# A change to a kernel

A Trainium2 kernel in Tile. Each change is traced through the code before it is run; then its result is given, and at the end why.

## The inputs

From the reference program:

~~~python
D_MODEL = 1024
BATCH = 1
SEQ = 256
DEPTH = 2
GRID_W = 64
CTX_LEN = 256
N_MIXERS = 2
D_FF = 4 * D_MODEL
CONV_WIDTH = 31
CONV_DIM = D_MODEL
MLSTM_INNER = 2 * D_MODEL
MLSTM_HEADS = 4
MLSTM_HEAD_DIM = MLSTM_INNER // MLSTM_HEADS
QKV_CONV_WIDTH = 5
CHUNK = 128
N_A = (DEPTH + 1) // 2
N_B = DEPTH // 2
ALPHA = (2 * DEPTH) ** 0.25
BETA = (8 * DEPTH) ** -0.25
LN_EPS = 1e-5
kernel_name = 'hybrid_conformer_mlstm_dit_block'
_drawn_inputs = setup_inputs
def setup_inputs(seed: int = 0) -> dict:
    key = jax.random.key(seed)
    ks = iter(jax.random.split(key, 48))
    def nrm(shape, scale):
        return jax.random.normal(next(ks), shape, jnp.float32) * scale
    D, E, H = D_MODEL, MLSTM_INNER, MLSTM_HEADS
    i_bias = nrm((N_B, 2, H), 0.1)
    f_bias = jnp.linspace(3.0, 6.0, H)[None, None, :] + nrm((N_B, 2, H), 0.1)
    b_gate = jnp.concatenate([i_bias[:, 0], f_bias[:, 0], i_bias[:, 1], f_bias[:, 1]], axis=-1)
    return {
        'x': nrm((BATCH, SEQ, D), 1.0),
        'c': nrm((BATCH, D), 1.0),
        'ctx': nrm((BATCH, CTX_LEN, D), 1.0),
        'c_ctx': nrm((D,), 1.0),
        'ada_w': nrm((DEPTH, D, 6 * D), 0.5 * D ** -0.5),
        'ada_b': nrm((DEPTH, 6 * D), 0.02),
        'ln1_g': 1.0 + nrm((DEPTH, D), 0.05),
        'ln1_b': nrm((DEPTH, D), 0.02),
        'ln2_g': 1.0 + nrm((DEPTH, D), 0.05),
        'ln2_b': nrm((DEPTH, D), 0.02),
        'mlp_w1': nrm((DEPTH, D, D_FF), D ** -0.5),
        'mlp_w2': nrm((DEPTH, D_FF, D), BETA * D_FF ** -0.5),
        'conv_w_pw1': nrm((N_A, D, 2 * CONV_DIM), D ** -0.5),
        'conv_b_pw1': nrm((N_A, 2 * CONV_DIM), 0.02),
        'conv_w_dw': nrm((N_A, CONV_WIDTH, CONV_DIM), CONV_WIDTH ** -0.5),
        'conv_b_dw': nrm((N_A, CONV_DIM), 0.02),
        'conv_ln_g': 1.0 + nrm((N_A, CONV_DIM), 0.05),
        'conv_ln_b': nrm((N_A, CONV_DIM), 0.02),
        'conv_w_pw2': nrm((N_A, CONV_DIM, D), BETA * CONV_DIM ** -0.5),
        'conv_b_pw2': nrm((N_A, D), 0.02),
        'ml_w_up': nrm((N_B, D, 2 * E), D ** -0.5),
        'ml_w_conv': nrm((N_B, QKV_CONV_WIDTH, E), QKV_CONV_WIDTH ** -0.5),
        'ml_b_conv': nrm((N_B, E), 0.02),
        'ml_w_q': nrm((N_B, E, E), E ** -0.5),
        'ml_w_k': nrm((N_B, E, E), E ** -0.5),
        'ml_w_v': nrm((N_B, E, E), E ** -0.5),
        'ml_w_gate': nrm((N_B, 3 * E, 4 * H), (3 * E) ** -0.5),
        'ml_b_gate': b_gate,
        'ml_w_o': nrm((N_B, E, 2 * E), E ** -0.5),
        'ml_b_o': nrm((N_B, 2 * E), 0.02),
        'ml_gn_g': 1.0 + nrm((N_B, E), 0.05),
        'ml_skip': 1.0 + nrm((N_B, E), 0.05),
        'ml_w_down': nrm((N_B, E, D), BETA * E ** -0.5),
    }
def setup_inputs(seed=0):
    import zlib
    import numpy as np
    out = dict(_drawn_inputs(seed))
    spreads = {}
    factors = {'ada_b': 3.146,
     'conv_b_pw1': 8.0,
     'conv_b_dw': 8.0,
     'conv_ln_g': 8.0,
     'conv_ln_b': 22.548,
     'conv_b_pw2': 8.0,
     'ml_b_conv': 8.0,
     'ml_b_o': 25.839,
     'ml_gn_g': 28.757,
     'ml_skip': 27.235}
    for name, (base, spread) in spreads.items():
        noise = np.random.default_rng([zlib.crc32(name.encode()), seed]).standard_normal(out[name].shape)
        drawn = base * np.exp(spread * noise) if base else spread * noise
        out[name] = __import__('jax').numpy.asarray(drawn.astype(out[name].dtype))
    for name, factor in factors.items():
        out[name] = (out[name] * factor).astype(out[name].dtype)
    return out
~~~

## The kernel

This version passes the check below. Parts that the changes do not touch are left out, as marked.

~~~python
from contextlib import ExitStack, nullcontext
import concourse.bass as bass
import concourse.tile as tile
from concourse import mybir
from concourse.masks import make_identity, make_lower_triangular, make_upper_triangular
from concourse._compat import with_exitstack
F32 = mybir.dt.float32
F32R = mybir.dt.float32r
I32 = mybir.dt.int32
AF = mybir.ActivationFunctionType
ALU = mybir.AluOpType
P = 128
D = 1024
DT = D // P
E = 2048
ET = E // P
# ... lines 17 to 20 left out
DH = E // H
NTAP = 31
L = 128
# ... lines 24 to 28 left out
class Z:
# ... lines 30 to 37 left out
    apsum = 'mm'
    nu2 = 3
    dpsum = 'mm'
# ... lines 41 to 59 left out
def hybrid_kernel(ctx: ExitStack, tc: tile.TileContext, xT, vecs_d, taps_d, bdw_d, ada0_w, ada_w, adaT_w, adaU_w, wg_d, pw1a, pw1, pw2, w1_0, w2_0,
                  w1_1, w2_1, up_x, up_z, wv, wo, bo_d, wk, wq, wqT, wdown, rows_d, out):
    nc = tc.nc
    PSUM = bass.MemoryType.PSUM
    con = ctx.enter_context(tc.tile_pool(name="con", bufs=1))
# ... lines 65 to 68 left out
    dp = ctx.enter_context(tc.tile_pool(name="dp", bufs=1, space=bass.MemoryType.DRAM))
# ... lines 70 to 73 left out
    def tmp(tag, dt=F32):
        return tp.tile([P, T], dt, tag=tag, name=nm(tag), bufs={"E": 4, "S": 2, "L": 2, "F": 1}[tag])
# ... lines 76 to 80 left out
    def psum(tag="mm"):
        return pp.tile([P, 512], F32, tag=tag, name=nm(tag), bufs={"mm": 3, "ln": 2, "fl": 1, "cv": 2}[tag])
# ... lines 83 to 102 left out
    et = tmp("E")
# ... lines 104 to 108 left out
    ones_r = con.tile([P, P], F32R, name="ones")
    ones = ones_r.bitcast(F32)
# ... lines 111 to 114 left out
    nc.vector.memset(inv_c, 1.0 / D)
# ... lines 116 to 122 left out
    def split(hi, lo, src):
        c = nc.scalar.copy(hi, src)
        lastsub[0] = nc.vector.tensor_tensor(lo, src, hi.bitcast(F32), op=ALU.subtract).ins
        return c.ins
    lastsub = [None]
    anchors = []
    def split_w(src, make=None):
        n = src.shape[-1]
        if make is not None:
            his, los = [], []
            for i in range(0, n, T):
                his.append(make(F32R))
                los.append(make(F32R))
                split(his[-1], los[-1], src[:, i:i + T])
# ... lines 137 to 139 left out
        anchors.append(split(hi, lo, src))
# ... lines 141 to 152 left out
        nc.tensor.matmul(ps, wh, xl, start=False, stop=False)
        lastmm[0] = nc.tensor.matmul(ps, wl, xh, start=False, stop=stop).ins
    lastmm = [None]
    def wide(ps, w, r, start, stop):
        n = r[0][0].shape[-1] // 2
        seq = [(0, kt) for kt in range(4)] + [(1, kt) for kt in range(8)] + [(0, kt) for kt in range(4, 8)]
        for i, (low, kt) in enumerate(seq):
# ... lines 160 to 165 left out
        for kt in range(8):
# ... lines 167 to 172 left out
    def joined(ps):
        n = ps.shape[-1] // 2
        t = tmp("E")
# ... lines 176 to 179 left out
        nc.tensor.matmul(ps, xh, wh, start=start, stop=False)
        nc.tensor.matmul(ps, xl, wh, start=False, stop=False)
        return nc.tensor.matmul(ps, xh, wl, start=False, stop=stop).ins
    def kcol(w, kt):
        if isinstance(w[0], list):
# ... lines 185 to 189 left out
    def gemm_steps(w_ap, groups, rhs, n, epi, ko=0, pre=None, spare={}, ahead=False):
        if isinstance(rhs, dict):
            parts = [(LO, rhs[0]), (HI, rhs[1])]
        else:
            parts = [(slice(0, n), rhs)]
        kh_n = len(parts[0][1]) // 8
        groups = list(groups)
# ... lines 197 to 204 left out
        todo = [(g, kh, m) for gi, g in enumerate(groups) for kh in range(kh_n) for m in (0, 1) if 2 * gi + m >= ko]
# ... lines 206 to 208 left out
        if ko:
            ws, pss = [], []
            for m in range(ko):
# ... lines 212 to 217 left out
                pss.append(psum("mm" if m < 3 else "cv")[:, :n])
# ... lines 219 to 227 left out
        for gi, g in enumerate(groups):
# ... lines 229 to 231 left out
            pss = {m: psum(spare.get(2 * gi + m, "mm"))[:, :n] for m in ms}
            for kh in range(kh_n):
                for m in ms:
                    w = weights(*todo.pop(0))
                    for sl, r in parts:
# ... lines 237 to 249 left out
    def gemm2_steps(w_ap, groups, rhs, order, epi, keep, ko=0, pre=None, again=None, two=None):
# ... lines 251 to 259 left out
        for i, (s, sl) in enumerate(order):
            r = [(h_[:, sl], l_[:, sl]) for h_, l_ in rhs] if not isinstance(rhs, dict) else rhs[s]
            k0 = ko if i == 0 else 0
            if k0:
                if two:
                    pss = [two[m // 2][:, HALVES[m % 2][1]] for m in range(k0)]
                else:
                    pss = [psum("mm" if m < 3 else "cv")[:, :C] for m in range(k0)]
# ... lines 268 to 283 left out
    cs = con.tile([P, DT, 48], F32, name="cs")
    nc.vector.memset(cs, 0.0)
    ada = [con.tile([P, 48, 2], F32, name=f"ada{l}") for l in range(2)]
    mark_unit = [None]
    def ada_mm(ps, blocks, v=0, first=True, last=True, kts=range(DT)):
        for kt in kts:
            j = kt % 4
            a = mark_unit[0] = nc.tensor.matmul(ps[32 * j:32 * j + 32], cs[:, kt, 14 - 2 * v:46 - 2 * v], blocks[kt],
# ... lines 292 to 294 left out
    def ada_fold(sb, n, nu=1, tag="fl"):
# ... lines 296 to 302 left out
    def ada_load(l, u, make=None, halves=(0, 1)):
        ts = []
        for half in halves:
            if make is None:
                raw = raw_load(ada_w[l, u, half])
                ts += [raw[:, i * 512:(i + 1) * 512] for i in range(4)]
            else:
                for i in range(4):
                    t = make()
                    nc.sync.dma_start(t, ada_w[l, u, half, :, i * 512:(i + 1) * 512])
                    ts.append(t)
        return ts
    class Ada:
        def __init__(self, l, u0, nu):
            self.l, self.u0, self.nu, self.n = l, u0, nu, 0
        def mm(self, blocks=None, kts=range(DT)):
            n = self.n
            if n == 0 and 0 in kts:
                self.ps = psum("fl")
            ada_mm(self.ps, blocks or ada_load(self.l, self.u0 + n), n, n == 0, n == self.nu - 1, kts)
            if DT - 1 not in kts:
                return
            self.n += 1
            if self.n == self.nu:
                self.sb = tmp("F")
                if self is ada_s2:
                    nc.scalar.copy(self.sb, self.ps)
                else:
                    nc.vector.tensor_copy(self.sb, self.ps)
        def end(self):
            nu, o = self.nu, _OFF[f"ada_b{self.l}"][0] + 4 * self.u0
            tr = ada_fold(self.sb, 512, nu)
            nc.vector.tensor_tensor(
                ada[self.l][:, 4 * self.u0:4 * (self.u0 + nu), :].rearrange("p (v b) s -> p b v s", b=4),
# ... lines 337 to 381 stand in the diff
    def comb(l, gname, bname, sc, sh, streams=(0, 1)):
        ca = con.tile([P, 2, DT], F32, name=nm("ca"))
        cb = con.tile([P, 2, DT], F32, name=nm("cb"))
        for s in streams:
            nc.vector.scalar_tensor_tensor(ca[:, s, :], ad(l, s, sc), 1.0, VA(gname), op0=ALU.add, op1=ALU.mult)
            nc.vector.scalar_tensor_tensor(cb[:, s, :], ad(l, s, sc), 1.0, VA(bname), op0=ALU.add, op1=ALU.mult)
            nc.vector.tensor_tensor(cb[:, s, :], cb[:, s, :], ad(l, s, sh), op=ALU.add)
        return ca, cb
    def alpha_cols(gname, bname):
        t = con.tile([P, 2, DT], F32, name=nm("al"))
        with tc.issue_after(lastsub[0]):
            nc.vector.tensor_scalar(t[:, 0, :], VA(gname), ALPHA, None, op0=ALU.mult)
            nc.vector.tensor_scalar(t[:, 1, :], VA(bname), ALPHA, None, op0=ALU.mult)
        return t
    LO, HI = slice(0, C), slice(C, T)
    HALVES = [(0, LO), (1, HI)]
    class Norm:
        def __init__(self, n, bufs):
            self.n, self.ts, self.i = n, [], 0
            self.acc, self.k, self.s2 = bufs
        def add(self, t):
            if t is self.ts[0]:
                d_ = con.tile([P, 1], F32, name=nm("warm"))
                nc.scalar.activation(d_, eps, AF.Sqrt)
            elif t is self.ts[1]:
                nc.vector.tensor_tensor(self.acc, self.ts[0], t, op=ALU.add)
            else:
                nc.vector.tensor_tensor(self.acc, self.acc, t, op=ALU.add)
        def mean(self):
            kp = psum("ln")[:, :self.n]
            nc.tensor.matmul(kp, inv_h, self.acc, start=True, stop=True)
# ... lines 413 to 423 left out
        def shift(self, t):
# ... lines 425 to 428 left out
            else:
                sq = tmp(self.square)[:, :n]
                nc.scalar.activation(sq, t, AF.Square)
                nc.vector.tensor_tensor(self.s2, self.s2, sq, op=ALU.add)
            if self.i == 5:
                nc.vector.tensor_tensor(self.acc, self.ts[4], t, op=ALU.add)
            elif self.i > 5:
                nc.vector.tensor_tensor(self.acc, self.acc, t, op=ALU.add)
            self.i += 1
        def finish(self):
# ... lines 439 to 442 left out
            with tc.issue_after(a.ins):
                for b in range(nb):
                    nc.tensor.matmul(ps[:, b:b + 1], self.acc[:, b * P:(b + 1) * P], inv_c, start=True, stop=True)
# ... lines 446 to 474 left out
    def affine_half(hi, lo, src, s, ca, cb, f):
        t = tmp("S")[:, :C]
# ... lines 477 to 482 left out
    def affine_split(hi, lo, src, ca, cb, f, shared=False, after=None):
        t = tmp("S")
# ... lines 485 to 495 left out
        lastlo.append(nc.vector.tensor_tensor(lo, t, hi.bitcast(F32), op=ALU.subtract).ins)
# ... lines 497 to 503 left out
    ps0 = [psum("cv" if m == 3 else "mm") for m in range(KO0)]
# ... lines 505 to 508 left out
    def start0(f):
# ... lines 510 to 512 left out
        loads = [(raw, ada0_w[f]), (wr[:, :KO0 * P], pw1a[f]), (t, xT[f * P:(f + 1) * P, :])]
        if f == 0:
            loads += [(bdw[:, 0:C], taps_d)]
        for d_, s_ in loads:
# ... lines 517 to 520 left out
        ps = psum("fl")[:, :2 * P]
# ... lines 522 to 551 left out
    F0, G1, G2 = [tab[:, i * L:(i + 1) * L] for i in range(3)]
    WCS = padp.tile([P, 2, L], F32, name="WCS")
    HCS = padp.tile([P, 4, 2, C], F32, name="HCS")
    def sines(t_, tz, sq_, keep=lambda o: o, mid=None, last=None):
        keep(nc.vector.tensor_scalar(tz, t_, 1.0 / L, MAGIC, op0=ALU.mult, op1=ALU.add))
        keep(nc.vector.tensor_scalar(tz, tz, MAGIC, -float(L), op0=ALU.subtract, op1=ALU.mult))
        keep(nc.vector.tensor_tensor(t_, t_, tz, op=ALU.add))
        keep(nc.vector.scalar_tensor_tensor(tz, t_, -1.0, t_, op0=ALU.mult, op1=ALU.max))
        keep(nc.vector.tensor_scalar(t_, tz, -1.0, L / 4, op0=ALU.mult, op1=ALU.add))
        keep(nc.vector.tensor_tensor(sq_, t_, t_, op=ALU.mult))
# ... lines 562 to 568 left out
        return keep(nc.vector.scalar_tensor_tensor(t_, tz, SIN[0], t_, op0=ALU.add, op1=ALU.mult))
    def taps(banks):
        for i in range(2):
            for g_, ps in enumerate(banks):
# ... lines 573 to 579 left out
    bdw = padp.tile([P, D], F32, name="bdw")
# ... lines 581 to 589 left out
    def silu():
        for i in range(2):
            keep(nc.vector.tensor_tensor(cs[:, :, 14 + i], sgc[:, i * DT:(i + 1) * DT], cc[:, i * DT:(i + 1) * DT],
# ... lines 593 to 644 left out
    later = tc.high_priority(-100)
# ... lines 646 to 665 left out
    nc.vector.tensor_scalar(G1, jj, fp, ph1, op0=ALU.mult, op1=ALU.add)
# ... lines 667 to 675 left out
    split(FH, FL, F0)
    mc = padp.tile([P, 3], F32, name="mc")
    for i_, c_ in enumerate((31.5, 95.5)):
# ... lines 679 to 685 left out
    ge32, ge96, lt32 = [masked(n_, i_) for i_, n_ in enumerate(("ge32", "ge96", "lt32"))]
    F96 = [FH[0:96, :], FL[0:96, :]]
    WIN = [[(F96, 0)], [(ge32, 0), (lt32, 1)], [(ge96, 0), (F96, 1)], [(ge32, 1)]]
    with tc.issue_after(lastload[0]):
        nc.sync.dma_start(bdw, bdw_d.broadcast_to([P, D]))
# ... lines 691 to 702 left out
    def wgq_load():
        g = len(wqs)
        kt, n = (0, 4, 8, 13)[g], (4, 4, 5, 3)[g]
        blocks = []
        for k in range(n):
            ts = [tmp("E") if k == n - 1 and g > 1 else U() for _ in range(4)]
            for i, t in enumerate(ts):
# ... lines 710 to 712 left out
    def wgq_group(g):
        if g == 0:
            wqs_ps.append(psum("fl"))
        for kt, blocks in wqs[g]:
            for i, b in enumerate(blocks):
# ... lines 718 to 721 left out
    def wgq_copy():
        wqs_ps.append(tmp("F"))
        nc.scalar.copy(wqs_ps[1], wqs_ps[0])
    def wgq_last():
        qsb = wqs_ps[1]
        qtr = psum("fl")
# ... lines 728 to 731 left out
    def rows_tile():
        return xp.tile([P, 2, D], F32, tag="res", name=nm("res"), bufs=1)
    A = padp.tile([P, 4, D], F32, name="A")
    a_dr = [dp.tile([P, 4, 2 * P], F32, name=f"a_dr{h}") for h in range(2)]
# ... lines 736 to 738 left out
    def pw1_epi(m, ps):
        f, gate = m // 2, m % 2 == 0
        if gate:
            sg = tmp("E")
# ... lines 743 to 758 left out
    def a_split(h):
        for t in range(2):
            split(*[a_[t][:, 0:2 * P] for a_ in a_parts(h)], A[:, t, h * 512:h * 512 + 2 * P])
    def vturn3(f, a):
        h, m = divmod(f, 4)
# ... lines 764 to 775 left out
    def turn(f, a):
# ... lines 777 to 780 left out
        for t in range(2):
            split(*[a_[t][:, sl] for a_ in a_parts(f // 4)], tr[:, t * P:(t + 1) * P])
        nc.scalar.copy(A[:, 2:4, f * P:(f + 1) * P], tr[:, 2 * P:4 * P].rearrange("p (b c) -> p b c", b=2))
        if f == 3:
            with tc.issue_after(mark["tr"]):
                ada_g1.mm(first, range(4, 8))
# ... lines 787 to 795 left out
    def fwd(h, tt, xfs):
        sl = slice(h * 512, (h + 1) * 512)
        ps_[tt] = [], list(xfs[::-1])
        a = None
        for b in (0, 1) if tt > 1 and h == 0 else (1, 0):
            if tt < 2:
                w_ = [(fm[k], a_parts(h)[q][t]) for k, q in ((0, 0), (1, 0), (0, 1)) for fm, t in WIN[2 * tt + b]]
                for i, (fm, t) in enumerate(w_):
# ... lines 804 to 816 left out
    def products(h, tt):
        done, todo = ps_[tt]
        xf3 = todo.pop(0).rearrange("p (g c) -> p g c", g=2)
        p1, p2 = [F() if h == 0 or tt % 2 else tmp("E") for _ in range(2)]
        nc.vector.tensor_tensor(p1.rearrange("p (g c) -> p g c", g=2), xf3, HCS[:, 2 * h:2 * h + 2, 0, :], op=ALU.mult)
        mark["pr", tt] = nc.vector.tensor_tensor(p2.rearrange("p (g c) -> p g c", g=2), xf3, HCS[:, 2 * h:2 * h + 2, 1, :], op=ALU.mult).ins
        done.insert(0, (p1, p2))
    def back(h, tt, o):
        sl = slice(h * 512, (h + 1) * 512)
        for i in (0, 1) if h else (1, 0):
            g_ = (G1, G2)[i]
# ... lines 828 to 875 left out
    def pw1_next(m, ps):
        while turns:
            turns.pop(0)()
        if m == 3:
            first.extend(ada_load(0, 4))
            with tc.issue_after(lastmm[0]):
                ada_g1.mm(first, range(4))
        if m == 1:
            for i in range(2):
                with tc.issue_after(mark["gate"]):
                    nc.scalar.dma_start(c_dr[i].rearrange("(k p) -> p k", p=P), cs[:, :, 14 + i])
# ... lines 887 to 892 left out
        if m == 11:
            rest.extend(ada_load(0, 6, halves=(1,)))
            with tc.issue_after(lastmm[0]):
                ada_s2.mm(half + rest, range(4))
# ... lines 897 to 907 left out
        if m == 4:
            blocks = ada_load(0, 5)
            with tc.issue_after(lastmm[0]):
                ada_g1.mm(blocks)
# ... lines 912 to 915 left out
        if m == 8:
            for i, tag in enumerate("SLSL"):
                half.append(tmp(tag))
                with tc.issue_after(lastload[0]):
                    nc.sync.dma_start(half[i], ada_w[0, 6, 0, :, i * 512:(i + 1) * 512])
        if m == 10:
            pw2_raw.extend(raw_load(pw2[g, 0]) for g in range(2))
    c_dr = dp.tile([2, D], F32, name="c_dr")
    def c_rows(dst):
        for k in range(4):
            mark["rows"] = nc.sync.dma_start(dst[k // 2][k % 2], c_dr[k // 2:k // 2 + 1, k % 2 * 512:k % 2 * 512 + 512].broadcast_to([P, 512])).ins
    def row_sum(l, col, s, half, w, dump):
        o = ada[l][:, col, s:s + 1]
        nc.vector.tensor_tensor_reduce(dump, w, crow[s][half], 1.0, o if half else V(f"ada_b{l}", col),
                                       op0=ALU.mult, op1=ALU.add, accum_out=o)
    crow, unit9 = [], []
    def unit9_step(k):
        if k % 2 == 0:
            with tc.issue_after(mark["rows"]):
                raw = raw_load(adaU_w[k // 2])
            unit9[:] = [tmp("E")] + [raw[:, i * 512:(i + 1) * 512] for i in range(4)]
        for i in range(2):
            n = k % 2 * 2 + i
            for s_ in range(2):
                row_sum(0, 36 + k, s_, i, unit9[n + 1], unit9[n + s_])
    def fill_end():
        ada_mm(ada_s2.ps, second, 1, False, True, range(4, 8))
        ada_s2.sb = tmp("F")
        nc.scalar.copy(ada_s2.sb, ada_s2.ps)
    first, half, rest = [], [], []
# ... lines 946 to 968 left out
    with tc.issue_after(mark["fwd", 2]):
        ada_mm(ada_s2.ps, half + rest, 0, False, False, range(4, 8))
# ... lines 971 to 973 left out
    def silu(s):
        apply_norm(s, 0)
        for f in range(DT):
# ... lines 977 to 986 left out
            y = tmp("S")[:, LO]
# ... lines 988 to 990 left out
            cast = split(t[:, LO], t[:, HI], y)
# ... lines 992 to 1011 left out
    HD = maker(hp, "hid", 2 * DT)
# ... lines 1013 to 1043 left out
    for i, _ in enumerate(gemm2_steps(pw2, range(4), sact, HALVES, pw2_epi, HD, ko=4, pre=pre2, two=lead2)):
# ... lines 1045 to 1048 left out
    def mlp(w1, w2, uu, res, n, g2, feed, hmake, after, each1=None, each=None, keep=None, pre=None):
        def part(c):
            hid = {}
            def e1(m, ps, s=None, sl=slice(0, n)):
                r, q = tmp("E")[:, :ps.shape[-1]], tmp("E")[:, :ps.shape[-1]]
# ... lines 1054 to 1061 left out
                split(hid[m][0][:, sl], hid[m][1][:, sl], q)
                if each1:
                    each1(c, m, s)
            groups = range(4 * c, 4 * c + 4)
            if keep and c == 0:
                gemm2(w1, groups[:3], uu, HALVES, e1, keep, ko=3)
                gemm(w1, groups[3:], uu, n, lambda m, ps: e1(m + 6, ps))
            else:
                gemm(w1, groups, uu, n, e1, ko=0 if c else 3 + Z.pre4 if pre else 3, pre=pre if c == 0 else None)
            after(c)
            def e2(m, ps, s=None, sl=slice(0, n)):
                for s_, g, sl_ in g2:
                    if s is None or s == s_:
                        p_ = ps if s is not None else ps[:, sl_]
                        nc.vector.scalar_tensor_tensor(res[m][:, sl_], p_, g[:, m:m + 1], res[m][:, sl_],
                                                       op0=ALU.mult, op1=ALU.add)
                if c == 3:
                    feed(m, s)
                if each:
                    each(c, m, s)
            hs = [hid[i] for i in range(8)]
            if keep and c == 3:
                gemm2(w2[c], range(4), hs, HALVES[::-1], e2, keep, again=AGAIN)
            else:
                gemm(w2[c], range(4), hs, n, e2, ko=Z.kw2)
        for c in range(4):
            part(c)
    al = alpha_cols("ln1_g0", "ln1_b0")
    def after0(c):
# ... lines 1091 to 1097 stand in the diff
    Norm.square = "S"
    with tc.issue_after(loaded[0]):
        c_rows(crow)
    def each1(c, m, s):
        if c == 0 and uside:
            for _ in range(Z.nu2):
                next(uside[0], None)
        if c == 0 and m > 2:
            for _ in range(1 if m < 6 else 3):
                ada_g2.step()
        if c in (1, 2):
            ada_n1.step()
    def each0(c, m, s):
        if c < 3:
            (ada_g2 if c == 0 and m < 4 else ada_n1).step()
    lns = norm_pair(maker(hp, "ln", 3))
    cab1, u1, sides = [], {}, []
    AGAIN = [4, 5, 6, 7, 0, 1, 2, 3]
    def feed0(m, s):
        sl = HALVES[s][1]
        lns[s].feed(x[m][:, sl])
        if len(lns[s].ts) == DT:
            lns[s].finish()
            if not cab1:
                cab1.extend(comb(1, "ln2_g0", "ln2_b0", "sc1", "sh1"))
            if s == 1:
                sides.append(u1_half(s))
        if s == 0 and sides:
            for _ in range(2):
# ... lines 1127 to 1142 left out
    v_dr = [dp.tile([P, 4, DH], F32, name=f"v_dr{h}") for h in range(H)]
    zs_dr = [dp.tile([P, 8, C], F32, name=f"zs_dr{h}") for h in range(H)]
    xc_dr = [dp.tile([P, 4, T], F32, name=f"xc_dr{m}") for m in range(4)]
    xl_dr = [dp.tile([P, 8, C], F32, name=f"xl_dr{m}") for m in range(2)]
    def z_epi(m, ps):
        sg = tmp("E")
# ... lines 1149 to 1151 left out
    for i, _ in enumerate(gemm_steps(up_z, range(8), [[t[:, HI] for t in u1[f]] for f in range(DT)], C, z_epi, ko=3,
# ... lines 1153 to 1157 left out
    r_dr = dp.tile([P, 2, D], F32, name="r_dr")
    vr = rows_tile().rearrange("p a (b m j) -> p a b m j", m=DT, j=32)
    for f in range(0, DT, 2):
        t = tmp("S")
# ... lines 1162 to 1171 left out
    def x_epi(m, ps):
# ... lines 1173 to 1182 left out
        acc, sg = tmp("E"), tmp("E")
        nc.scalar.activation(s2_(acc), pad[:, :, 0:C], AF.Identity, scale=V("w_conv", m * QTAP), bias=V("b_conv", m))
        for k in range(1, QTAP):
            nc.vector.scalar_tensor_tensor(s2_(acc), pad[:, :, k:k + C], V("w_conv", m * QTAP + k), s2_(acc),
                                           op0=ALU.mult, op1=ALU.add)
        nc.scalar.activation(sg, acc, AF.Silu)
        nc.scalar.dma_start(xc_dr[m // 4][:, m % 4, :], sg)
        sk = tmp("E")
# ... lines 1191 to 1232 left out
    def xc_load(m0):
        rx = raw_load(xc_dr[m0 // 4].rearrange("p b c -> p (b c)"))
        make = U if m0 < 12 else XC
        for j in range(4):
            ts = make(F32R), make(F32R)
            for s, sl in HALVES:
                split(ts[s][:, LO], ts[s][:, HI], rx[:, j * T + sl.start:j * T + sl.stop])
            xcs.append(ts)
    vstep = 0
    for _ in gemm_steps(wv, range(8), xm, T, v_epi):
# ... lines 1243 to 1251 left out
        if vstep > ET:
            ada_n2.step()
# ... lines 1254 to 1265 left out
    S = {}
    xcl = [(t[1],) for t in xcs]
    QW = C + 16
    def queries(h):
        qq = []
        def q_epi(m, ps):
# ... lines 1272 to 1274 left out
            split(t[:, 0, :C], t[:, 1, :C], joined(ps))
            split(t[:, 0, C:], t[:, 1, C:], rk[:, 4 * h + m, :])
            qq.append((t[:, 0, :], t[:, 1, :]))
        for i, _ in enumerate(gemm_steps(wq, range(2 * h, 2 * h + 2), xcl, T, q_epi, pre=preq)):
            if i % 2:
                ada_n2.step()
        return qq
    def pair(p):
        qq = [queries(2 * p + i) for i in range(2)]
        flush()
        acc = [psum(t) for t in ("ln", "ln", "cv", "fl")]
        todo = []
        def scores(n):
            while len(todo) > n:
                m, r = todo.pop(0)
                for b in range(4):
                    t, o_ = xcs[m][b // 2], b % 2 * P
                    mm3(acc[b], t[:, o_:o_ + P], t[:, C + o_:C + o_ + P], *r, m == 0, m == ET - 1)
        def end():
            scores(0)
            for b in range(4):
                t = X()
                nc.scalar.mul(t, acc[b], DH ** -0.5)
                for i in range(2):
                    S[2 * p + i, b] = t[:, i * C:(i + 1) * C]
        for m in range(ET):
# ... lines 1301 to 1304 left out
            for i in range(2):
# ... lines 1306 to 1308 left out
                split(r[0][:, i * C:(i + 1) * C], r[1][:, i * C:(i + 1) * C], ps[:, :C])
# ... lines 1310 to 1312 left out
            if m % 2:
                ada_n2.step()
# ... lines 1315 to 1332 left out
    ng_dr = dp.tile([NG, C], F32, name="ng_dr")
    guard = con.tile([P, 2, NG], F32, name="guard")
    def decay(_):
        gT = tmp("L")
# ... lines 1337 to 1342 left out
        gs = tmp("S")[:, 0:64].rearrange("p (b c) -> p b c", b=4)
        nc.vector.tensor_tensor(gs, gk[:, 0:64].rearrange("p (b c) -> p b c", b=4),
                                VA("b_gate").rearrange("p (b c) -> p b c", b=4), op=ALU.add)
        gb_ = [tmp("L"), tmp("E"), tmp("E")]
# ... lines 1347 to 1377 left out
            nc.tensor.matmul(reg, cum, lf[:, :, c], start=True, stop=False)
            nc.tensor.matmul(reg, ones, up1[:, :, c], start=False, stop=True)
        nc.vector.tensor_copy(bsb, bps[:, 0:4 * NG].rearrange("p (b c) -> p b c", b=4))
        nc.vector.tensor_tensor(acol, ig, bsb, op=ALU.subtract)
        yield
        aT = psum("ln")
        for b in range(4):
            nc.tensor.transpose(aT[:NG, b * P:(b + 1) * P], acol[:, b, :], ident)
        aR, mR = tmp("S"), tmp("S")
        nc.vector.tensor_copy(aR[:32, :], aT[:32, :])
        nc.vector.tensor_copy(aR[32:NG, LO], aT[32:NG, LO])
        nc.vector.tensor_copy(aR[32:NG, HI], aT[32:NG, T - 1:C - 1:-1])
        nc.vector.tensor_tensor_scan(mR[:NG, :], aR[:NG, :], aR[:NG, :], 0.0, op0=ALU.max, op1=ALU.max)
        nc.vector.tensor_scalar(negm[:32, :], mR[:32, HI], -1.0, None, op0=ALU.mult)
        nc.vector.tensor_scalar(negm[32:NG, :], mR[32:NG, T - 1:C - 1:-1], -1.0, None, op0=ALU.mult)
        nc.scalar.dma_start(ng_dr, negm)
        bsbs.append(bsb)
        yield
    bsbs = []
    def guards(_):
        bsb = bsbs[0]
        yield
        mT = psum("ln")
        for t in range(2):
            nc.tensor.transpose(mT[:, t * NG:(t + 1) * NG], negm[:, t * P:(t + 1) * P], ident[:NG, :NG])
        yield
        nc.vector.tensor_tensor(guard, mT[:, 0:2 * NG].rearrange("p (t c) -> p t c", t=2), bsb[:, 2:4, :],
                                op=ALU.subtract)
        nc.scalar.activation(guard, guard, AF.Exp)
    for p in range(2):
        pair(p)
    rx = raw_load(wo[0, 0, 0])
    preo = [split_w(rx[:, i * 1024:(i + 1) * 1024]) for i in range(2)]
    rng = {(0, 0): (0, C), (0, 1): (0, C), (0, 2): (0, C), (0, 3): (P, C),
           (1, 0): (0, C), (1, 1): (0, C), (1, 3): (0, C), (1, 2): (0, P)}
    blocks = [[0, 1, 2, 3], [0, 1, 3, 2]]
    close_pool()
    close_pool()
    close_pool()
    qe = open_pool("qe")
    mask = qe.tile([P, 2, 2, P], F32, name="mask")
    nc.gpsimd.memset(mask, 0.0)
    nc.gpsimd.tensor_scalar(mask[:, 0, 0, :], upper, -1.0, -NEG, op0=ALU.add, op1=ALU.mult)
    nc.gpsimd.tensor_scalar(mask[:, 1, 1, :], lower, -1.0, -NEG, op0=ALU.add, op1=ALU.mult)
    XL, OG, PW = maker(qe, "xl", ET), maker(qe, "og", 13), maker(qe, "pw", 14)
    BO, ES = [lambda n_=n_, w_=w_, b_=b_: qe.tile([P, 2, w_], F32, tag=n_, name=nm(n_), bufs=b_) for n_, w_, b_ in (("bo", C, 1), ("es", C, 1))]
    BLK = [slice(0, P), slice(P, C)]
    def rows(dst, src):
# ... lines 1426 to 1435 stand in the diff
        short = PW(F32R)
        nbs = tmp("L").rearrange("p (d t) -> p d t", d=2)
        for d in range(2):
            cidx = gcol(d, h)
            nc.sync.dma_start(nbs[:, d, :], ng_dr[cidx:cidx + 1, :].broadcast_to([P, C]))
        for d in range(2):
            cidx = gcol(d, h)
            nb = nbs[:, d, :]
            yield
            for i, b in enumerate(blocks[d]):
                q0, q1 = rng[d, b]
                if i != 1:
                    et = tmp("S")
                e_ = et[:, HI] if i == 1 else et[:, q0:q1]
                if b < 2:
                    nc.scalar.activation(e_, nb[:, q0:q1], AF.Exp, bias=acol[:, b, cidx:cidx + 1])
                else:
                    mk = mask[:, d, :, :].rearrange("p a t -> p (a t)")
                    off = {(0, 2): 0, (0, 3): 0, (1, 3): 0, (1, 2): P}[d, b]
                    nc.vector.scalar_tensor_tensor(e_, nb[:, q0:q1], acol[:, b, cidx:cidx + 1],
                                                   mk[:, off:off + q1 - q0], op0=ALU.add, op1=ALU.add)
                    nc.scalar.activation(e_, e_, AF.Exp)
                nc.vector.tensor_tensor(e_, e_, S[h, b][:, q0:q1], op=ALU.mult)
                if q1 - q0 == C:
                    t = PW(F32R)
                    hi, lo = t[:, LO], t[:, HI]
                else:
                    hi, lo = short[:, 2 * d * P:(2 * d + 1) * P], short[:, (2 * d + 1) * P:(2 * d + 2) * P]
                split(hi, lo, e_)
# ... lines 1465 to 1484 left out
    for i in range(2):
        rx = raw_load(xl_dr[i].rearrange("p b c -> p (b c)"))
        for j in range(8):
            t = XL(F32R)
            split(t[:, LO], t[:, HI], rx[:, j * C:(j + 1) * C])
            xls.append((t[:, LO], t[:, HI]))
    og, yy, rden, sums = {}, {}, {}, {}
    def gate_o(h):
        for d in range(2):
            bo = rows(BO().rearrange("p a b -> p (a b)"), bo_d[h:h + 1, d * DH:(d + 1) * DH])
            pss = [psum(), psum("fl" if d and h != 2 else "mm")]
# ... lines 1496 to 1525 left out
    def attend(h):
# ... lines 1527 to 1531 left out
        for t in range(2):
            for d in range(2):
                ps = psum("cv")
                bl = [b for b in blocks[d] if rng[d, b][0] <= t * P < rng[d, b][1]]
                for i, b in enumerate(bl):
# ... lines 1537 to 1570 left out
        for jp in range(2):
# ... lines 1572 to 1587 left out
            split(hi, lo, y)
# ... lines 1589 to 1591 left out
    def down(h):
        def load(make=None):
            ws = []
            for hf in range(2):
                raw = raw_load(wdown[h, hf])
                if make:
                    ws.append(list(zip(*split_w(raw, make))))
# ... lines 1599 to 1608 left out
        if h == 0:
            for hf, ws in enumerate(load()):
                for t in range(2):
                    ps = psum(("fl", "ln")[t])
                    mms(ps, ws, hf, t, True, True)
                    e_ = tmp("E")
                    nc.vector.tensor_tensor(e_, ps, G1[:, HF[hf]], op=ALU.mult)
                    nc.vector.tensor_tensor(R[:, t, HF[hf]], R[:, t, HF[hf]], e_, op=ALU.add)
                    yield
        elif h < H - 1:
            if h == 1:
                acc.extend([[psum(), psum("fl")], [psum(), psum()]])
            for hf, ws in enumerate(load()):
                for t in range(2):
                    mms(acc[t][hf], ws, hf, t, h == 1, False)
                    yield
        else:
            for t in range(2):
                for hf in range(2):
                    mms(acc[t][hf], pre3, hf, t, False, True)
                    with tc.issue_after(normed[0]) if t else nullcontext():
                        residual(t, hf, acc[t][hf], G1)
# ... lines 1631 to 1637 left out
    def load3():
        ws = []
        for hf in range(2):
            ws.append(list(zip(*split_w(raw_load(wdown[H - 1, hf]), XL))))
            yield ws
    def residual(t, hf, ps, G):
        e_ = tmp("E")
        nc.vector.tensor_tensor(e_, ps, G[:, HF[hf]], op=ALU.mult)
        nc.vector.tensor_tensor(R[:, t, HF[hf]], R[:, t, HF[hf]], e_, op=ALU.add)
        if hf == 0:
            nst[t] = con.tile([P, 2, 6], F32, name=nm("st")), con.tile([P, 4], F32, name=nm("mv"))
        nc.vector.bn_stats(nst[t][0][:, hf, :], R[:, t, HF[hf]])
# ... lines 1650 to 1658 left out
    def ln1_rows(t, pinned=False):
        mv = row_norm(t, pinned)
        if t == 0:
            o = nc.vector.scalar_tensor_tensor(mv[:, 3:4], mv[:, 0:1], -1.0, mv[:, 2:3], op0=ALU.mult, op1=ALU.mult)
            for g_ in range(2):
                nc.scalar.activation(R[:, t, HF[g_]], R[:, t, HF[g_]], AF.Identity, scale=mv[:, 2:3], bias=mv[:, 3:4])
            return o.ins
        for g_ in range(2):
            o = nc.vector.tensor_scalar(R[:, t, HF[g_]], R[:, t, HF[g_]], mv[:, 0:1], mv[:, 2:3], op0=ALU.subtract,
                                        op1=ALU.mult)
        return o.ins
    acc, pre3, nst, normed, roots = [], [], {}, [], []
    def chain(names):
        for n_ in names.split():
            yield from dict(G=decay, T=guards, W=weights, o=gate_o, V=values, A=attend, D=down, E=early)[n_[0]](int(n_[1]))
# ... lines 1674 to 1702 left out
    def ln1(tr, t, g_, vector=False, low=True, y=None, blocks=range(4)):
        ts = BLK[t]
        y = y or tmp("SL"[vector])
# ... lines 1706 to 1717 left out
    def ada_unit(blocks, kts=range(DT)):
        pin[0] = True
        ada_n3.mm(blocks, kts)
        pin[0] = False
    units = [ada_load(1, 10)]
    with tc.issue_after(loaded[0]):
        units.append(ada_load(1, 11, PW))
# ... lines 1725 to 1730 left out
    ada_unit(units[0])
    ada_unit(units[1], range(4))
    with tc.issue_after(scaled):
# ... lines 1734 to 1736 left out
        ada_unit(units[1], range(4, 8))
# ... lines 1738 to 1742 left out
    HD, WX = maker(qf, "hid", 2 * DT), maker(qf, "wx", 16)
    G2, GA, BA, GN, BN = G5 = [qf.tile([P, D], F32, name=f"row{i}") for i in range(5)]
# ... lines 1745 to 1747 left out
    def rescale(t):
        for sl in HF:
# ... lines 1750 to 1752 left out
    def gate2():
        for v in range(2):
            ps = psum()
            for k in range(2):
                nc.tensor.matmul(ps, fold_r[:, 2 * v + 1:2 * v + 2].broadcast_to([P, P]), parts[k], start=k == 0, stop=k == 1)
            nc.vector.tensor_tensor(G2[:, HF[v]], ps, G2[:, HF[v]], op=ALU.add)
    def finish(t):
        mv = row_norm(t)
        o_ = [tmp("ES"[t]) for _ in range(2)]
        if t == 0:
            nc.vector.scalar_tensor_tensor(mv[:, 3:4], mv[:, 0:1], -1.0, mv[:, 2:3], op0=ALU.mult, op1=ALU.mult)
            for hf in range(2):
                nc.scalar.activation(o_[hf], R[:, t, HF[hf]], AF.Identity, scale=mv[:, 2:3], bias=mv[:, 3:4])
            for hf in range(2):
                nc.gpsimd.tensor_tensor(o_[hf], o_[hf], GN[:, HF[hf]], op=ALU.mult)
                nc.gpsimd.tensor_tensor(o_[hf], o_[hf], BN[:, HF[hf]], op=ALU.add)
                nc.sync.dma_start(out[0:P, HF[hf]], o_[hf])
            return
        for hf in range(2):
            nc.vector.scalar_tensor_tensor(o_[hf], R[:, t, HF[hf]], mv[:, 0:1], GN[:, HF[hf]],
                                           op0=ALU.subtract, op1=ALU.mult)
        for hf, a, b in ((0, 0, 512), (1, 0, 256), (1, 256, 512)):
            sl = slice(hf * 512 + a, hf * 512 + b)
            nc.vector.scalar_tensor_tensor(o_[hf][:, a:b], o_[hf][:, a:b], mv[:, 2:3], BN[:, sl], op0=ALU.mult, op1=ALU.add)
            nc.sync.dma_start(out[t * P:(t + 1) * P, sl], o_[hf][:, a:b])
    def part(ps, sl):
        e_ = tmp("E")[:, :ps.shape[-1]]
        nc.vector.tensor_tensor(e_, ps, G2[:, sl], op=ALU.mult)
        return nc.vector.tensor_tensor(R[:, 1, sl], R[:, 1, sl], e_, op=ALU.add)
    def quarter(q, ps=None):
        sl = slice(q * C, (q + 1) * C)
        if ps is not None:
            part(ps, sl)
        if q == 0:
            nst[1] = con.tile([P, 4, 6], F32, name=nm("st")), con.tile([P, 4], F32, name=nm("mv"))
        return nc.vector.bn_stats(nst[1][0][:, q, :], R[:, 1, sl]).ins
    acc = None
    for c in range(4):
        hid = {}
        def e1(m, ps):
            r_, q_ = joined(ps), tmp("E")[:, :C]
            nc.vector.scalar_tensor_tensor(q_, r_, 0.0, r_, op0=ALU.max, op1=ALU.mult)
            t_ = HD(F32R)
            hid[m] = t_[:, :C], t_[:, C:]
            split(*hid[m], q_)
        gemm(w1_1, range(4 * c, 4 * c + 4), u2, T, e1, ko=0 if c else 3 + Z.pre4, pre=pre1 if c == 0 else None,
             spare={} if c else {4: "fl"})
# ... lines 1800 to 1806 stand in the diff
            if c == 1:
                gate2()
            rescale(c - 1)
        def w2_mm(w, kt, t, hf):
            ts = BLK[t]
            mm3t(acc[t][hf], hid[kt][0][:, ts], hid[kt][1][:, ts], w[0][hf], w[1][hf],
                 c == 0 and kt == 0, kt == DT - 1 and c == (2 if t and hf else 3))
        last = []
        for k2 in range(4):
            raw = raw_load(w2_1[4 * c + k2])
            for i in range(2):
                kt = 2 * k2 + i
                if c == 3 and k2 < 2:
                    last.append((kt, split_w(raw[:, i * 1024:(i + 1) * 1024], WX)))
                    continue
                w = split_w(raw[:, i * 1024:(i + 1) * 1024])
                w = [[w_[:, sl] for sl in HF] for w_ in w]
                if c == 3:
                    last.append((kt, w))
                else:
                    for t in range(2):
                        for hf in range(2):
                            w2_mm(w, kt, t, hf)
        if last:
            nc.scalar.activation(con.tile([P, 1], F32, name=nm("warm")), eps, AF.Sqrt)
            for hf in range(2):
                for kt, w in last:
                    w2_mm(w, kt, 0, hf)
                residual(0, hf, acc[0][hf], G2)
                if hf == 0:
                    part(acc[1][1], HF[1])
# ... lines 1838 to 1840 left out
            part(acc[1][0], HF[0])
            for q in range(2):
                quarter(q)
            for q, sl in HALVES:
                ps = psum()[:, :C]
                for i, (kt, w) in enumerate(last):
# ... lines 1847 to 1856 left out
def _turned(np):
    return np.arange(DH).reshape(4, 4, 32).transpose(1, 0, 2).reshape(DH)
def _layout(np, i):
    g = {k: np.asarray(v) for k, v in i.items()}
    a, turned = {}, _turned(np)
    xs = np.arange(D).reshape(4, DT, 32).transpose(1, 0, 2).reshape(D)
    for n in ("conv_w_pw1", "mlp_w1", "ml_w_up"):
        g[n] = np.concatenate([g[n][:1][:, xs], g[n][1:]])
    for n in ("conv_w_pw2", "mlp_w2", "conv_b_pw2", "ln1_g", "ln1_b", "ln2_g", "ln2_b"):
        g[n] = np.concatenate([g[n][:1][..., xs], g[n][1:]])
    ab = g["ada_b"][1].reshape(6, D)
    for n in ("ada_w", "ada_b"):
        t = g[n].reshape(2, -1, 6, D)
        g[n] = np.concatenate([t[:1][..., xs], np.concatenate([t[1:, :, :2][..., xs], t[1:, :, 2:]], axis=2)]).reshape(g[n].shape)
    a["xT"] = np.concatenate([g["ctx"][0], g["x"][0]], axis=0).T[xs]
    glu = np.arange(D)
    for h in (0, 512):
        glu[h:h + 256] = h + np.arange(256).reshape(4, 2, 32).transpose(1, 0, 2).reshape(256)
    vec = {
        "c_ctx": _cols(g["c_ctx"]), "c": _cols(g["c"][0]),
        "b_pw1": _cols(g["conv_b_pw1"][0].reshape(2, D)[:, glu].reshape(-1)),
        "cln_g": _cols(g["conv_ln_g"][0]), "cln_b": _cols(g["conv_ln_b"][0]),
        "b_pw2": _cols(g["conv_b_pw2"][0]), "b_conv": _cols(g["ml_b_conv"][0]),
        "w_conv": g["ml_w_conv"][0].T.reshape(ET, P, QTAP).transpose(1, 0, 2).reshape(P, ET * QTAP),
        "gn_g": _cols(g["ml_gn_g"][0]), "skip": _cols(g["ml_skip"][0]),
        "b_gate": np.tile(g["ml_b_gate"][0], (P, 4)),
    }
    for l in range(2):
        vec[f"ada_b{l}"] = _cols(g["ada_b"][l])
        for n in ("ln1_g", "ln1_b", "ln2_g", "ln2_b"):
            vec[f"{n}{l}"] = _cols(g[n][l])
    a["vecs_d"] = np.concatenate([vec[n] for n, _ in _VECS], axis=1)
    a["bdw_d"] = g["conv_b_dw"][0][None]
    wdw = np.concatenate([g["conv_w_dw"][0], a["bdw_d"]], axis=0)
    a["taps_d"] = wdw.reshape(32, 4, C).transpose(1, 0, 2).reshape(P, C)
# ... lines 1892 to 1898 stand in the diff
    wg = np.stack([wg[0], wg[1], wg[2][:, turned]])
    a["wg_d"] = wg.reshape(3, ET, P, 16).transpose(0, 2, 1, 3).reshape(3, P, 256)
    pw1 = g["conv_w_pw1"][0].reshape(D, 2, D)[:, :, glu].reshape(D, 2, DT, P).transpose(0, 2, 1, 3)[:, :, ::-1, :].reshape(D, 2 * D)
    a["pw1a"] = pw1[:, :512].reshape(DT, P, 512)
    a["pw1"] = _blocks(pw1[:, 512:])
    a["pw2"] = _blocks(g["conv_w_pw2"][0])
    for l in range(2):
        a[f"w1_{l}"] = _blocks(g["mlp_w1"][l])
        a[f"w2_{l}"] = np.stack([_blocks(g["mlp_w2"][l][c * D:(c + 1) * D]) for c in range(4)])
    a["up_x"] = _blocks(g["ml_w_up"][0][:, :E])
    a["up_z"] = _blocks(g["ml_w_up"][0][:, E:])
    a["wv"] = _blocks(g["ml_w_v"][0].reshape(E, H, DH)[..., turned].reshape(E, E))
    a["wo"] = g["ml_w_o"][0].reshape(4, 4, P, 2, H, DH).transpose(4, 3, 0, 2, 1, 5).reshape(H, 2, 4, P, 2048)
    a["bo_d"] = g["ml_b_o"][0].reshape(2, H, DH).transpose(1, 0, 2).reshape(H, 2 * DH)
    a["wk"] = (g["ml_w_k"][0].T.reshape(2, 2, 4, P, 8, 2, P).transpose(0, 4, 3, 1, 5, 2, 6).reshape(2, 8, P, 2048))
    a["wq"] = _blocks(g["ml_w_q"][0])
# ... lines 1915 to 1921 stand in the diff
def kernel(**inputs):
    import numpy as _np
    import concourse.bacc as _bacc
    import concourse.tile as _tile
    from concourse import mybir as _mybir
    from concourse.bass_utils import run_bass_kernel_spmd as _run
    nc = _bacc.Bacc("TRN2", target_bir_lowering=False, num_devices=1)
    arrays, args = _layout(_np, inputs), []
    for name in _NAMES:
        arr = arrays[name]
        args.append(nc.dram_tensor(name, arr.shape, _mybir.dt.from_np(arr.dtype), kind="ExternalInput").ap())
    o = nc.dram_tensor("out_0", (C, D), _mybir.dt.float32, kind="ExternalOutput").ap()
    with _tile.TileContext(nc) as tc:
        hybrid_kernel(tc, *args, o)
    r = _run(nc, [{n: arrays[n] for n in _NAMES}], core_ids=[0])
    return _np.ascontiguousarray(r.results[0]["out_0"]).reshape(1, C, D)
~~~

## The check

Each version is built for the chip and then run in the instruction-level simulator with its race detector on. The run must end, and the outputs must be finite and agree with the reference within bounds. A version can fail by a data race, a semaphore race, a deadlock, NaN or inf, wrong values, a read of memory that it has not written, or a refusal by the build. The simulator fills memory that was never written with NaN and refuses most reads of bytes that still belong to an earlier tile. Tile gives a tile its slot at its first write; tiles of one tag take their slots in the order in which the code first writes them, while other ready work may be reordered; a deadlock over slots is found when the kernel is built.

## Change 1, to the kernel above

~~~diff
--- before.py
+++ after.py
@@ -337,45 +337,27 @@
                 tr[:, 0:8 * nu].rearrange("p (b v s) -> p b v s", b=4, s=2),
                 vecs[:, o:o + 4 * nu].rearrange("p (v b o) -> p b v o", b=4, o=1).broadcast_to([P, 4, nu, 2]), op=ALU.add)
     class AdaV:
-        def __init__(self, l, units, streams, rows=()):
-            self.l, self.units, self.streams, self.i, self.acc = l, list(units) + list(rows), streams, 0, []
-            self.ncol, self.loads = len(units), []
+        def __init__(self, l, units, streams, done=None):
+            self.l, self.units, self.streams, self.i, self.loads, self.done = l, units, streams, 0, [], done
         def step(self):
             n, kt = divmod(self.i - len(self.loads), DT)
             if n == len(self.units):
+                if self.done:
+                    self.done()
+                self.done = None
                 return
             w = self.loads.pop(0) if self.loads else self.load()
             if self.i < DT * len(self.units):
                 self.loads.append(self.load())
-            if n < self.ncol:
-                b, half = divmod(kt, 2)
-                col = 4 * self.units[n] + b
-                for s in self.streams:
-                    row_sum(self.l, col, s, half, w, tmp("S") if s == 0 else w)
-                return
-            if kt == 0:
-                self.acc.append(tmp("S"))
-            a, c = self.acc[-1], cs[:, kt, 14 + self.streams[0]:15 + self.streams[0]]
-            if kt == 0:
-                nc.vector.tensor_scalar(a, w, c, None, op0=ALU.mult)
-            else:
-                nc.vector.scalar_tensor_tensor(a, w, c, a, op0=ALU.mult, op1=ALU.add)
+            b, half = divmod(kt, 2)
+            for s in self.streams:
+                row_sum(self.l, 4 * self.units[n] + b, s, half, w, tmp("S") if s == 0 else w)
         def load(self):
             n, kt = divmod(self.i, DT)
-            u = self.units[n]
             w = adp.tile([P, 512], F32, tag="ar", name=nm("ar"), bufs=2)
-            nc.sync.dma_start(w, adaT_w[u - 2 * (u > 5) if self.l else u - 2, kt // 2, kt % 2] if n < self.ncol
-                              else ada_w[self.l, u, kt // 4, :, kt % 4 * 512:kt % 4 * 512 + 512])
+            nc.sync.dma_start(w, adaT_w[self.units[n], kt // 2, kt % 2])
             self.i += 1
             return w
-        def row(self, i, dst):
-            parts = tmp("E", F32R), tmp("E", F32R)
-            split(*parts, self.acc[i])
-            ps = psum(("mm", "fl")[i])
-            for k, part_ in enumerate(parts):
-                nc.tensor.matmul(ps, ones_r, part_, start=k == 0, stop=k == 1)
-            with tc.high_priority(-300):
-                nc.vector.tensor_tensor(dst, ps, dst, op=ALU.add)
     def ad(l, s, which):
         i = ["sh1", "sc1", "g1", "sh2", "sc2", "g2"].index(which)
         return ada[l][:, i * DT:(i + 1) * DT, s]
@@ -1091,7 +1073,10 @@
         if c == 0:
             for f in range(DT):
                 nc.vector.tensor_scalar(x[f], x[f], al[:, 0, f:f + 1], al[:, 1, f:f + 1], op0=ALU.mult, op1=ALU.add)
-    ada_n1, ada_n2 = AdaV(1, range(4), (0, 1)), AdaV(1, range(6, 10), (1,), (4, 5))
+    g_dr = dp.tile([1, D], F32, name="g_dr")
+    def gate_row():
+        nc.scalar.dma_start(g_dr[0].rearrange("(k p) -> p k", p=P), ada[1][:, 16:24, 1])
+    ada_n1, ada_n2 = AdaV(1, range(4), (0, 1)), AdaV(1, (6, 7, 8, 9, 4, 5), (1,), gate_row)
     ada_g2 = AdaV(0, (10, 11), (0, 1))
     t = hp.tile([P, D], F32, name="crow")
     crow[:] = [[t[:, 0:512], t[:, 512:1024]], [tmp("L"), tmp("L")]]
@@ -1426,10 +1411,8 @@
         nc.sync.dma_start(dst, src.broadcast_to([P, dst.shape[-1]]))
         return dst
     HF = [slice(0, 512), slice(512, 1024)]
-    G1 = rows(qe.tile([P, D], F32, name="G1"), rows_d[0:1])
+    G1 = rows(qe.tile([P, D], F32, name="G1"), g_dr)
     R = rows_tile()
-    for i in range(2):
-        ada_n2.row(i, G1[:, HF[i]])
     pw = {}
     def weights(h):
         es = tmp("F").rearrange("p (d t) -> p d t", d=2) if h % 2 else ES()
@@ -1800,7 +1783,7 @@
         if c == 0:
             acc = [[psum("ln") for _ in range(2)], [psum("cv") for _ in range(2)]]
             for i, t_ in enumerate(G5):
-                rows(t_, rows_d[i + 1:i + 2])
+                rows(t_, rows_d[i:i + 1])
             parts = tmp("S", F32R), tmp("L", F32R)
             split(*parts, ada_n3.sb)
         elif c < 3:
@@ -1892,7 +1875,7 @@
     aw = g["ada_w"].reshape(2, DT, P, 6 * D)
     a["ada_w"] = aw.reshape(2, 2, 4, P, 12, 512).transpose(0, 4, 1, 3, 2, 5).reshape(2, 12, 2, P, 2048)
     turn_ = lambda l: aw[l].reshape(2, 512, 12, 4, P).transpose(2, 3, 0, 4, 1)
-    a["adaT_w"] = np.concatenate([turn_(1)[[0, 1, 2, 3, 6, 7, 8, 9]], turn_(0)[[10, 11]]])
+    a["adaT_w"] = np.concatenate([turn_(1)[:10], turn_(0)[10:]])
     a["adaU_w"] = turn_(0)[9].reshape(2, 2, 2, P, 512).transpose(0, 3, 1, 2, 4).reshape(2, P, 2048)
     a["ada0_w"] = aw[0, :, :, :2 * D].reshape(DT, P, 2, DT, P).transpose(3, 1, 0, 2, 4).reshape(DT, P, 2048)
     wg = g["ml_w_gate"][0].reshape(3, H, DH, 16)
@@ -1915,7 +1898,7 @@
     a["wqT"] = g["ml_w_q"][0].T.reshape(ET, P, E)
     a["wdown"] = g["ml_w_down"][0].reshape(H, 4, P, 2, 512).transpose(0, 3, 2, 1, 4).reshape(H, 2, P, 2048)
     a["w2_1"] = g["mlp_w2"][1].reshape(16, 2, P, D).transpose(0, 2, 1, 3).reshape(16, P, 2048)
-    a["rows_d"] = np.stack([ab[2], ab[5], g["ln1_g"][1], g["ln1_b"][1], g["ln2_g"][1], g["ln2_b"][1]])
+    a["rows_d"] = np.stack([ab[5], g["ln1_g"][1], g["ln1_b"][1], g["ln2_g"][1], g["ln2_b"][1]])
     return {k: np.ascontiguousarray(v) for k, v in a.items()}
 _NAMES = ["xT", "vecs_d", "taps_d", "bdw_d", "ada0_w", "ada_w", "adaT_w", "adaU_w", "wg_d", "pw1a", "pw1", "pw2", "w1_0", "w2_0", "w1_1", "w2_1", "up_x",
           "up_z", "wv", "wo", "bo_d", "wk", "wq", "wqT", "wdown", "rows_d"]
~~~

### Trace

1. The diff by hunk.
 - AdaV: `rows` becomes `done`. The `ncol` test, the `acc` tiles (tag S) and `row` (tag E parts, PSUM "mm"/"fl", a matmul with ones) go. Every unit now uses `row_sum`, and `load` indexes `adaT_w[self.units[n], ...]`.
 - New DRAM tile `g_dr` [1, 1024], and `gate_row`, a scalar-queue DMA from `ada[1][:, 16:24, 1]`. `ada_n2` takes units (6,7,8,9,4,5), stream 1, done=gate_row.
 - `G1` is loaded from `g_dr`; the two `row` calls go.
 - The G5 rows read `rows_d[i]`.
 - `adaT_w` holds `turn_(1)[:10]` and `turn_(0)[10:]`.
 - `rows_d` loses `ab[2]`.

2. Weight indices. `turn_` gives [12, 4, 2, 128, 512]. Ten units of layer 1 plus two of layer 0 make 12. `ada_n1` reads 0..3, `ada_n2` reads 6..9 then 4, 5, and `ada_g2` reads 10, 11, which are layer 0's units 10 and 11. The old indices 8 and 9 held those same two. All indices are in bounds and name the right unit.

3. Gate values. For unit 4, kt 0, `divmod(0, 2)` gives b=0, half=0 and column 16. The row sum covers inputs 0..511 with `crow[1][0]`, starting from `V("ada_b1", 16)`. At kt 1 it covers 512..1023 and starts from `o`. Unit 5, kt 7 gives column 23. So columns 16..23 are g1, bias included, and dropping `ab[2]` from the row loses nothing. The input permutation `xs` touches only parts 0 and 1 of layer 1, so part 2 is in natural order in both versions.

4. Does the DRAM row have the right order? `g_dr[0].rearrange("(k p) -> p k", p=P)` puts column k, partition p at k*128+p. The source is [128, 8] with an element step of 2, and the destination is [128, 8]; the sizes agree. The form matches that of `c_dr[i].rearrange(...)` with `cs[:, :, 14 + i]`, both fp32, so no cast is asked of the scalar queue. The partition stays in dim 0 on the SBUF side. The layout is correct if the DMA is issued.

5. `rows_d` now has five rows: ab[5], ln1_g, ln1_b, ln2_g, ln2_b. G5 is G2, GA, BA, GN, BN, with i=0..4. Each destination gets the row it had before.

6. Is `crow[1]` still alive for units 4 and 5? It is two tiles of tag L, with two buffers. The next printed L tile is `gT` in `decay`. `decay` runs only through `chain`, which is defined after both `pair` calls and after G1. Steps made in `queries` and `pair` precede that. Stream 1 passes `w` as the dump, so no S slot is asked for behind `gs`. No circular slot wait shows. `crow[0]` is not used by stream 1.

7. Ring "ar", two buffers. Step 1 loads two tiles and uses the first; each later step pops one and loads one. The next tile's first write waits for the `row_sum` of the tile two before it. The `row_sum` dump overwrites the tile it reads, as for units 6..9. No later reader of `w` remains.

8. When is `done` called? The work index is `self.i - len(self.loads)`. At call 1, i=0 and the index is 0; after the loads i=2 with one tile queued. At call 2 the index is 2-1=1. At call 25, i=25 and one is queued, giving index 24: n=3, kt=0. At call 48, i=48 and one is queued, giving index 47: n=5, kt=7. That call does the last row sum, skips the load since 48<48 is false, and returns without `done`. Only call 49 sees i=48 and an empty queue, so `divmod(48, 8)` gives n=6=len(units), and `gate_row` issues the DMA. The old class finished all its work at call 48, and `row` was called separately.

9. Are there 49 calls? `todo` in `gemm_steps` has an entry per (group, kh, m), and the contraction over 16 tiles has kh_n=2. For wv, 8*2*2=32 units. With one yield per unit and `vstep` counted from 1, `vstep > ET` holds for 17..32: 16 calls. In `queries`, two groups give 2*2*2=8 yields, odd i giving 4 calls, over four heads 16. In `pair`, m odd gives 8 calls, over two pairs 16. The total is 48. The yield lines and the increment of `vstep` are left out, so this rests on the one-yield-per-unit reading; the old kernel's requirement of exactly 48 calls agrees with it.

10. Is that kind of exact count found elsewhere in this code? `ada_g2` needs 16. In part 0, m=3,4,5 come twice, by halves (6), m=6,7 give 3 each (6), and `each0` gives 4: total 16, with no spare. `ada_n1` needs 32 and gets 16+20=36, so the guard there is exercised. A spare call is therefore neither universal nor excluded, and for `ada_n2` the printed calls show none.

11. What follows with 48 calls? The remaining printed code between `pair(1)` and G1 is `raw_load(wo...)`, the pool closes, the mask and the makers, none of which calls `ada_n2.step` or `gate_row`. Then `rows(qe.tile(...), g_dr)` reads 1024 words of a DRAM tile whose only writer is `gate_row`. With no writer there is no edge to wait on and no data: the bytes are unwritten. Were call 49 to occur, Tile would order the row sums, the DMA out and the broadcast load by semaphores, as the Trainium skill's DMA page requires for a DMA that reads what an earlier DMA wrote.

12. Removed pieces. The two matmuls with `ones_r` and the PSUM tiles "mm" and "fl" leave no reader behind; `acc` of the class has no other printed user. The `row` add into G1 had a wait on those banks, and both sides go together.

13. Weighing. Indices, layout, bias and slots close. The riskiest new access is the read of `g_dr` into `G1`, whose write hangs on a 49th `step`. The visible loops supply 48, so the forecast is a read of never-written memory, certain on every schedule if the count holds. The left-out yields and lines after `pair` leave real room for a spare call, in which case nothing else found would stop the version.

Verdict before the run: it reads memory that it has not written, or goes out of bounds (chance of passing: 48 in 100).

### Result

The version produced NaN or inf.

~~~text
NonfiniteError: g_dr_2218 has 131072 nan elements, 100%
~~~

## Trying a fix

Steps 8 to 11 found this. The message's 131072 NaN elements are 128 partitions times the 1024 words of `g_dr`, read into `G1` before any `gate_row`. Call 48 does the last sum, but `done` waits for call 49. The repair can call it with that last sum.

~~~diff
--- before.py
+++ after.py
@@ -343,7 +343,4 @@
             n, kt = divmod(self.i - len(self.loads), DT)
             if n == len(self.units):
-                if self.done:
-                    self.done()
-                self.done = None
                 return
             w = self.loads.pop(0) if self.loads else self.load()
@@ -353,4 +350,6 @@
             for s in self.streams:
                 row_sum(self.l, 4 * self.units[n] + b, s, half, w, tmp("S") if s == 0 else w)
+            if self.done and not self.loads:
+                self.done()
         def load(self):
             n, kt = divmod(self.i, DT)
~~~

After a call's sums `self.loads` is empty only at call 48, so `gate_row` runs once, after columns 16 to 23 are complete, and any further call returns early. Tile can then order the sums, the write of `g_dr` and its load into `G1`. The risks left are a fault hidden behind the NaN, such as the longer life of `crow[1]` or a layout slip; the trace's checks of both make these small. Chance of passing: 88 in 100.

The patched version passed the check.

The patched version passes, which confirms that `gate_row` now runs before `G1` reads `g_dr`; it was not run on a chip. The patch cures the fault: the missing write is emitted with the last sum, and Tile can order the sums, the write and the load. It gives up no part of the change and adds no extra call. `ada_n1` and `ada_g2` have no callback, so the code shows no second place to mend.

## Why change 1 failed

The rule comes from the class itself: a callback tested only on entry needs one call more than the work does, and the loops supply no spare one. With `gate_row` the only writer of `g_dr`, the DMA is never emitted.

Before the change nothing hung on a further call: `row` was called explicitly, and G1 was first loaded from `rows_d[0:1]`.

A chip would be harmed too (not run): G1 would take whatever HBM held and scale the down-projection added to `R`. The code settles this, since no instruction writes the row.

The trace in hindsight. The cause was reached, in steps 8, 9 and 11. The message reports NaN in `g_dr`, where the verdict expected a read of never-written memory; the bytes and the read are the same.

Step 9 is false in "the old kernel's requirement of exactly 48 calls": it needed at least 48, since its guard returned on any further call. That sentence could not exclude a 49th. Step 7 is false in "each later step pops one and loads one": call 48 pops a tile and loads none, as step 8 says, and the patch tests for the queue that this leaves empty.

Step 9 also rested on left-out yields and on the hidden `vstep` increment. The failure shows fewer than 49 calls. The patched version calls `gate_row` in call 48 and passes, so there are at least 48, hence exactly 48. That settles the doubt of steps 10 and 13 about a spare call. The trace named no second fault, and the run of the patched version showed none.

To carry over. When a change moves final work into a completion callback of a stepped helper, count whether the callback fires on the last working call or on the one after, and compare that with the number of calls the loops make before the result's first read.
